# Router tail reordered on the tensor engine, gate transposes moved to another PSUM bank, and one weight split on the scalar engine made later

A Trainium2 kernel in raw Bass, reviewed for correctness before it was run.

## The reference

~~~python
import math
import jax, jax.numpy as jnp
from jax import lax
import numpy as np
D_MODEL = 1024
BATCH = 1
SEQ = 256
DEPTH = 1
SSD_HEADS = 16
SSD_HEAD_DIM = 64
SSD_INNER = SSD_HEADS * SSD_HEAD_DIM
SSD_GROUPS = 2
SSD_STATE = 128
SSD_CONV = 4
SSD_CHUNK = 128
CONV_CH = SSD_INNER + 2 * SSD_GROUPS * SSD_STATE
SB_HEADS = 8
SB_HEAD_DIM = 64
SB_INNER = SB_HEADS * SB_HEAD_DIM
SB_BLOCK = 128
N_BRANCH = 2
MEM_LEN = 256
XA_HEADS = 4
XA_HEAD_DIM = 128
XA_INNER = XA_HEADS * XA_HEAD_DIM
N_EXPERTS = 32
TOP_K = 4
D_FF = D_MODEL
SWIGLU_LIMIT = 7.0
SWIGLU_ALPHA = 1.702
MOE_BLOCK = 256
EPS = 1e-6
SPLIT_Z = SSD_INNER
SPLIT_XBC = SPLIT_Z + CONV_CH
SPLIT_DT = SPLIT_XBC + SSD_HEADS
SPLIT_Q = SPLIT_DT + SB_INNER
SPLIT_K = SPLIT_Q + SB_INNER
SPLIT_V = SPLIT_K + SB_INNER
N_IN = SPLIT_V + N_BRANCH * D_MODEL
kernel_name = "hybrid_ssd_stickbreak_moe_block"
def rms_norm(x, g):
    xf = x.astype(jnp.float32)
    y = xf * lax.rsqrt(jnp.mean(xf * xf, axis=-1, keepdims=True) + EPS)
    return (y * g.astype(jnp.float32)).astype(x.dtype)
def causal_dwconv(u, w, b):
    c = u.shape[-1]
    y = lax.conv_general_dilated(u, w[:, None, :].astype(u.dtype), window_strides=(1,),
                                 padding=[(SSD_CONV - 1, 0)],
                                 dimension_numbers=('NWC', 'WIO', 'NWC'),
                                 feature_group_count=c)
    return y + b
def segsum(a):
    t = a.shape[-1]
    cs = jnp.cumsum(a, axis=-1)
    diff = cs[..., :, None] - cs[..., None, :]
    mask = jnp.tril(jnp.ones((t, t), dtype=bool))
    return jnp.where(mask, diff, -jnp.inf)
def ssd_chunked(xh, dt, a, bm, cm):
    bsz, s, h, p = xh.shape
    g, n = bm.shape[-2:]
    r = h // g
    c = s // SSD_CHUNK
    l = SSD_CHUNK
    dtype = xh.dtype
    xdt = (xh * dt[..., None].astype(dtype)).reshape(bsz, c, l, g, r, p)
    da = (dt * a).reshape(bsz, c, l, g, r).transpose(0, 3, 4, 1, 2)
    da_cs = jnp.cumsum(da, axis=-1)
    bc = bm.reshape(bsz, c, l, g, n)
    cc = cm.reshape(bsz, c, l, g, n)
    lmat = jnp.exp(segsum(da)).astype(dtype)
    cb = jnp.einsum('bclgn,bcsgn->bgcls', cc, bc)
    y_diag = jnp.einsum('bgrcls,bcsgrp->bclgrp', cb[:, :, None] * lmat, xdt)
    decay_states = jnp.exp(da_cs[..., -1:] - da_cs).astype(dtype)
    xw = xdt * decay_states.transpose(0, 3, 4, 1, 2)[..., None]
    states = jnp.einsum('bclgn,bclgrp->bcgrpn', bc, xw)
    chunk_tot = jnp.pad(da_cs[..., -1], ((0, 0), (0, 0), (0, 0), (1, 0)))
    decay_chunk = jnp.exp(segsum(chunk_tot)).astype(dtype)
    states0 = jnp.concatenate([jnp.zeros_like(states[:, :1]), states], axis=1)
    new_states = jnp.einsum('bgrzc,bcgrpn->bzgrpn', decay_chunk, states0)
    states_in = new_states[:, :-1]
    out_decay = jnp.exp(da_cs).astype(dtype).transpose(0, 3, 4, 1, 2)[..., None]
    y_off = jnp.einsum('bclgn,bcgrpn->bclgrp', cc, states_in) * out_decay
    return (y_diag + y_off).reshape(bsz, s, h, p)
def ssd_mixer(z, xbc_raw, dt_raw, conv_w, conv_b, dt_bias, a_log, d_skip, g_norm):
    bsz, s, _ = z.shape
    xbc = jax.nn.silu(causal_dwconv(xbc_raw, conv_w, conv_b))
    xs = xbc[..., :SSD_INNER]
    bm = xbc[..., SSD_INNER:SSD_INNER + SSD_GROUPS * SSD_STATE].reshape(bsz, s, SSD_GROUPS, SSD_STATE)
    cm = xbc[..., SSD_INNER + SSD_GROUPS * SSD_STATE:].reshape(bsz, s, SSD_GROUPS, SSD_STATE)
    xh = xs.reshape(bsz, s, SSD_HEADS, SSD_HEAD_DIM)
    dt = jax.nn.softplus(dt_raw.astype(jnp.float32) + dt_bias.astype(jnp.float32))
    a = -jnp.exp(a_log.astype(jnp.float32))
    y = ssd_chunked(xh, dt, a, bm, cm) + xh * d_skip[:, None]
    y = y.reshape(bsz, s, SSD_INNER) * jax.nn.silu(z)
    yg = rms_norm(y.reshape(bsz, s, SSD_GROUPS, SSD_INNER // SSD_GROUPS),
                  g_norm.reshape(SSD_GROUPS, SSD_INNER // SSD_GROUPS))
    return yg.reshape(bsz, s, SSD_INNER)
def stick_breaking_attention(q, k, v):
    bsz, s, h, dh = q.shape
    nb = s // SB_BLOCK
    scale = dh ** -0.5
    kt = k.transpose(0, 2, 1, 3)
    vt = v.transpose(0, 2, 1, 3)
    qb = q.reshape(bsz, nb, SB_BLOCK, h, dh).transpose(1, 0, 3, 2, 4)
    key_pos = jnp.arange(s)
    def block(args):
        q_blk, i = args
        q_pos = i * SB_BLOCK + jnp.arange(SB_BLOCK)
        logits = jnp.einsum('bhtd,bhsd->bhts', q_blk, kt).astype(jnp.float32) * scale
        mask = key_pos[None, :] < q_pos[:, None]
        log_beta = jax.nn.log_sigmoid(logits)
        log_stay = jnp.where(mask, jax.nn.log_sigmoid(-logits), 0.0)
        rev = lax.cumsum(log_stay, axis=3, reverse=True)
        after = jnp.concatenate([rev[..., 1:], jnp.zeros_like(rev[..., :1])], axis=-1)
        w = jnp.where(mask, jnp.exp(log_beta + after), 0.0)
        return jnp.einsum('bhts,bhsd->bthd', w.astype(vt.dtype), vt)
    out = lax.map(block, (qb, jnp.arange(nb)))
    return out.transpose(1, 0, 2, 3, 4).reshape(bsz, s, h * dh)
def memory_cross_attention(hn, memn, w_xq, w_xkv, w_xo):
    bsz, s, _ = hn.shape
    m = memn.shape[1]
    q = (hn @ w_xq).reshape(bsz, s, XA_HEADS, XA_HEAD_DIM)
    kv = memn @ w_xkv
    k = kv[..., :XA_INNER].reshape(bsz, m, XA_HEADS, XA_HEAD_DIM)
    v = kv[..., XA_INNER:].reshape(bsz, m, XA_HEADS, XA_HEAD_DIM)
    logits = jnp.einsum('bthd,bmhd->bhtm', q, k).astype(jnp.float32) * (XA_HEAD_DIM ** -0.5)
    p = jax.nn.softmax(logits, axis=-1).astype(v.dtype)
    o = jnp.einsum('bhtm,bmhd->bthd', p, v).reshape(bsz, s, XA_INNER)
    return o @ w_xo
def moe_ffn(hn, w_router, b_router, w_gu, b_gu, w_down, b_down):
    bsz, s, d = hn.shape
    t = bsz * s
    n_assign = t * TOP_K
    hf = hn.reshape(t, d)
    logits = (hf @ w_router + b_router).astype(jnp.float32)
    top_v, top_i = lax.top_k(logits, TOP_K)
    gate = jax.nn.softmax(top_v, axis=-1)
    e_flat = top_i.reshape(-1)
    tok_flat = jnp.arange(n_assign, dtype=jnp.int32) // TOP_K
    g_flat = gate.reshape(-1)
    order = jnp.argsort(e_flat)
    e_sorted = e_flat[order]
    tok_sorted = tok_flat[order]
    g_sorted = g_flat[order]
    counts = jnp.bincount(e_flat, length=N_EXPERTS)
    padded = (counts + MOE_BLOCK - 1) // MOE_BLOCK * MOE_BLOCK
    start = jnp.cumsum(counts) - counts
    pend = jnp.cumsum(padded)
    pstart = pend - padded
    rank = jnp.arange(n_assign, dtype=jnp.int32) - start[e_sorted]
    dest = pstart[e_sorted] + rank
    n_blocks = -(-n_assign // MOE_BLOCK) + N_EXPERTS
    n_rows = n_blocks * MOE_BLOCK
    row_tok = jnp.full((n_rows,), t, dtype=jnp.int32).at[dest].set(tok_sorted)
    row_gate = jnp.zeros((n_rows,), jnp.float32).at[dest].set(g_sorted)
    blk_start = jnp.arange(n_blocks) * MOE_BLOCK
    blk_expert = jnp.minimum(jnp.searchsorted(pend, blk_start, side='right'), N_EXPERTS - 1)
    xin = jnp.take(hf, row_tok, axis=0, mode='fill', fill_value=0).reshape(n_blocks, MOE_BLOCK, d)
    def expert_block(args):
        xb, e = args
        gu = xb @ w_gu[e] + b_gu[e]
        g_lin = jnp.minimum(gu[..., :D_FF], SWIGLU_LIMIT)
        u_lin = jnp.clip(gu[..., D_FF:], -SWIGLU_LIMIT, SWIGLU_LIMIT)
        act = g_lin * jax.nn.sigmoid(SWIGLU_ALPHA * g_lin) * (u_lin + 1.0)
        return act @ w_down[e] + b_down[e]
    yb = lax.map(expert_block, (xin, blk_expert)).reshape(n_rows, d)
    y = jnp.zeros((t, d), hn.dtype).at[row_tok].add(yb * row_gate[:, None].astype(yb.dtype), mode='drop')
    return y.reshape(bsz, s, d)
def setup_inputs(seed: int = 0) -> dict:
    key = jax.random.key(seed)
    ks = jax.random.split(key, 32)
    f32 = jnp.float32
    nrm = lambda k, shp, sc: jax.random.normal(k, shp, f32) * sc
    gain = lambda k, shp: 1.0 + 0.02 * jax.random.normal(k, shp, f32)
    u = jax.random.uniform(ks[5], (DEPTH, SSD_HEADS), f32)
    dt0 = jnp.exp(u * (math.log(0.1) - math.log(0.001)) + math.log(0.001))
    return {
        "x": nrm(ks[0], (BATCH, SEQ, D_MODEL), 1.0),
        "mem": nrm(ks[1], (BATCH, MEM_LEN, D_MODEL), 1.0),
        "g_mix": gain(ks[2], (DEPTH, D_MODEL)),
        "w_in": nrm(ks[3], (DEPTH, D_MODEL, N_IN), D_MODEL ** -0.5),
        "conv_w": nrm(ks[4], (DEPTH, SSD_CONV, CONV_CH), SSD_CONV ** -0.5),
        "conv_b": nrm(ks[6], (DEPTH, CONV_CH), 0.01),
        "dt_bias": dt0 + jnp.log(-jnp.expm1(-dt0)),
        "a_log": jnp.log(jax.random.uniform(ks[7], (DEPTH, SSD_HEADS), f32, 1.0, 16.0)),
        "d_skip": 1.0 + 0.1 * jax.random.normal(ks[8], (DEPTH, SSD_HEADS), f32),
        "g_ssd": gain(ks[9], (DEPTH, SSD_INNER)),
        "w_ssd_out": nrm(ks[10], (DEPTH, SSD_INNER, D_MODEL), SSD_INNER ** -0.5),
        "w_sb_out": nrm(ks[11], (DEPTH, SB_INNER, D_MODEL), SB_INNER ** -0.5),
        "w_out": nrm(ks[12], (DEPTH, D_MODEL, D_MODEL), D_MODEL ** -0.5),
        "g_xattn": gain(ks[13], (DEPTH, D_MODEL)),
        "g_mem": gain(ks[14], (DEPTH, D_MODEL)),
        "w_xq": nrm(ks[15], (DEPTH, D_MODEL, XA_INNER), D_MODEL ** -0.5),
        "w_xkv": nrm(ks[16], (DEPTH, D_MODEL, 2 * XA_INNER), D_MODEL ** -0.5),
        "w_xo": nrm(ks[17], (DEPTH, XA_INNER, D_MODEL), XA_INNER ** -0.5),
        "g_moe": gain(ks[18], (DEPTH, D_MODEL)),
        "w_router": nrm(ks[19], (DEPTH, D_MODEL, N_EXPERTS), D_MODEL ** -0.5),
        "b_router": nrm(ks[20], (DEPTH, N_EXPERTS), 0.01),
        "w_gu": nrm(ks[21], (DEPTH, N_EXPERTS, D_MODEL, 2 * D_FF), D_MODEL ** -0.5),
        "b_gu": nrm(ks[22], (DEPTH, N_EXPERTS, 2 * D_FF), 0.01),
        "w_down": nrm(ks[23], (DEPTH, N_EXPERTS, D_FF, D_MODEL), D_FF ** -0.5),
        "b_down": nrm(ks[24], (DEPTH, N_EXPERTS, D_MODEL), 0.01),
        "g_final": gain(ks[25], (D_MODEL,)),
    }
def reference(x, mem, g_mix, w_in, conv_w, conv_b, dt_bias, a_log, d_skip, g_ssd, w_ssd_out,
              w_sb_out, w_out, g_xattn, g_mem, w_xq, w_xkv, w_xo, g_moe, w_router, b_router,
              w_gu, b_gu, w_down, b_down, g_final):
    bsz, s, _ = x.shape
    h = x
    for i in range(DEPTH):
        n = rms_norm(h, g_mix[i])
        proj = n @ w_in[i]
        z = proj[..., :SPLIT_Z]
        xbc = proj[..., SPLIT_Z:SPLIT_XBC]
        dt_raw = proj[..., SPLIT_XBC:SPLIT_DT]
        q = proj[..., SPLIT_DT:SPLIT_Q].reshape(bsz, s, SB_HEADS, SB_HEAD_DIM)
        k = proj[..., SPLIT_Q:SPLIT_K].reshape(bsz, s, SB_HEADS, SB_HEAD_DIM)
        v = proj[..., SPLIT_K:SPLIT_V].reshape(bsz, s, SB_HEADS, SB_HEAD_DIM)
        gates = jax.nn.sigmoid(proj[..., SPLIT_V:])
        y_ssd = ssd_mixer(z, xbc, dt_raw, conv_w[i], conv_b[i], dt_bias[i], a_log[i],
                          d_skip[i], g_ssd[i]) @ w_ssd_out[i]
        y_sb = stick_breaking_attention(q, k, v) @ w_sb_out[i]
        merged = gates[..., :D_MODEL] * y_ssd + gates[..., D_MODEL:] * y_sb
        h = h + merged @ w_out[i]
        h = h + memory_cross_attention(rms_norm(h, g_xattn[i]), rms_norm(mem, g_mem[i]),
                                       w_xq[i], w_xkv[i], w_xo[i])
        h = h + moe_ffn(rms_norm(h, g_moe[i]), w_router[i], b_router[i], w_gu[i], b_gu[i],
                        w_down[i], b_down[i])
    return rms_norm(h, g_final)
_drawn_inputs = setup_inputs
def setup_inputs(seed=0):
    import zlib
    import numpy as np
    out = dict(_drawn_inputs(seed))
    spreads = {}
    factors = {'g_xattn': 6.092,
     'g_mem': 4.963,
     'b_gu': 44.394,
     'b_down': 51.048,
     'g_final': 7.864,
     'g_moe': 5.246,
     'b_router': 6.565}
    for name, (base, spread) in spreads.items():
        noise = np.random.default_rng([zlib.crc32(name.encode()), seed]).standard_normal(out[name].shape)
        drawn = base * np.exp(spread * noise) if base else spread * noise
        out[name] = __import__('jax').numpy.asarray(drawn.astype(out[name].dtype))
    for name, factor in factors.items():
        out[name] = (out[name] * factor).astype(out[name].dtype)
    return out
~~~

## The kernel before

This version passed the check below.

Parts that the change does not touch are left out, as marked.

~~~python
from contextlib import ExitStack
import numpy as np
import concourse.bass as bass
from concourse import mybir
F32 = mybir.dt.float32
F32R = mybir.dt.float32r
BF16 = mybir.dt.bfloat16
U32 = mybir.dt.uint32
I32 = mybir.dt.int32
ALU = mybir.AluOpType
ACT = mybir.ActivationFunctionType
AX = mybir.AxisListType
P = 128
D = 1024
T = 256
TB = T // P
KD = D // P
EPS = 1e-6
H_SSD, PD, NST, GRP = 16, 64, 128, 2
CONV = 4
NCB = (D + 2 * GRP * NST) // P
H_SB, DH = 8, 64
SB_IN = H_SB * DH
H_XA, DX = 4, 128
NE, TOPK, FF = 32, 4, 1024
LIM, ALPHA = 7.0, 1.702
COL_Z, COL_XBC = 0, D
COL_DT = COL_XBC + NCB * P
COL_Q = COL_DT + H_SSD
COL_K = COL_Q + SB_IN
COL_V = COL_K + SB_IN
COL_G = COL_V + SB_IN
RING = 12
RING_MOE = 16
CH = 2048
SW = 512
SLOTS = 64
GE = 4
BODY = 8
NIT = NE // BODY
NPASS = T // SLOTS
GROUPS = NPASS * NE // GE
TABW = (GROUPS + 1) * GE
EXP_CH = KD + FF // P // 2
# ... lines 45 to 59 left out
STRIPES = stripes()
FIRST = {}
for _n, _s in enumerate(STRIPES):
    FIRST.setdefault(_s[0], _n)
CHUNKS = [(n, c) for n, st in enumerate(STRIPES) for c in range(st[3] // 4)]
CHUNKS.remove((FIRST["xv"], 1))
CHUNKS.insert(CHUNKS.index((FIRST["xq"], 1)) + 1, (FIRST["xv"], 1))
CHUNK_AT = {c: i for i, c in enumerate(CHUNKS)}
FRONT_CH = len(CHUNKS)
EMPTIED = sorted(range(len(STRIPES)), key=lambda n: CHUNK_AT[(n, STRIPES[n][3] // 4 - 1)])
def emptied(n):
    if STRIPES[n][0] == "xbc":
        return "tap", 8 * (n + 1)
    before = EMPTIED[:EMPTIED.index(n) + 1]
    return STRIPES[n][5], sum(STRIPES[i][5] == STRIPES[n][5] and STRIPES[i][0] != "xbc" for i in before)
def products_done(n):
    return CHUNK_AT[(n, STRIPES[n][3] // 4 - 1)] + 1
SPLIT_CH = 2 * FIRST["ssd_out"]
SPLIT = 3
RING_SPLIT = RING - 2 * SPLIT - 1
LAST = FRONT_CH - RING
# ... lines 81 to 94 left out
STEP_CH = BODY * EXP_CH
# ... lines 96 to 98 left out
NORMED = [1, 3, 5, 7, 8, 9]
SQUARED = {"x": 1, "y": 5, "mem": 7, "h1": 8, "h2": 9, "final": 10}
ROW_MIX, ROW_XATTN, ROW_MEM, ROW_MOE, ROW_SSD = 0, KD, 2 * KD, 3 * KD, 4 * KD
ROW_CW = 5 * KD
ROW_CB = ROW_CW + CONV * NCB
ROWS = ROW_CB + NCB
def build(nc, x, mem, g_mix, w_in, conv_w, conv_b, dt_bias, a_log, d_skip, g_ssd, w_ssd_out,
# ... lines 106 to 110 left out
    with ctx:
        def sb(name, shape, dt=F32):
            return ctx.enter_context(nc.sbuf_tensor(name, shape, dt))
        def sem(name):
            return ctx.enter_context(nc.semaphore(name))
# ... lines 116 to 163 left out
        gate_d = sb("gate_d", [P, TB, NE])
        gateT = sb("gateT", [NE, TB, P])
        cnt_f = sb("cnt_f", [P, 1])
        cnt_i = sb("cnt_i", [P, 1], I32)
# ... lines 168 to 187 left out
        SBC = 3 * P
# ... lines 189 to 200 left out
        bgu = xcf[0:NE, 0:2 * FF]
        bdn = xcf[0:NE, 2 * FF:3 * FF]
        gfin = qT[:].rearrange("p a b -> p (a b)")
        xgT = [xs[:].rearrange("p b d -> p (b d)").rearrange("p (k s) -> p k s", k=KD),
# ... lines 205 to 220 left out
        ps = ctx.enter_context(nc.psum_tensor("ps", [P, 8, 512], F32))
        x_in, prm_in, dtw_in, mem_in, late_in, moe_in, gf_in = map(
            sem, ("x_in", "prm_in", "dtw_in", "mem_in", "late_in", "moe_in", "gf_in"))
        slot_full = [sem(f"slot_full{i}") for i in range(RING_MOE)]
        chunk_used = sem("chunk_used")
# ... lines 226 to 234 left out
        tap_out, conv_done, silu_done = sem("tap_out"), sem("conv_done"), sem("silu_done")
        stripe_out = {"act": sem("stripe_out_act"), "dve": sem("stripe_out_dve"), "tap": tap_out}
        dt_proj, dt_raw, dt_exp, dt_log, a_ready, da_ready = map(
            sem, ("dt_proj", "dt_raw", "dt_exp", "dt_log", "a_ready", "da_ready"))
# ... lines 239 to 248 left out
        xa_lg, xa_max, xa_exp, xa_prob, xa_tr, xa_trout, xa_o, xa_oout = map(
            sem, ("xa_lg", "xa_max", "xa_exp", "xa_prob", "xa_tr", "xa_trout", "xa_o", "xa_oout"))
        rt_done, rt_max, rt_exp, rt_mask, rk_done, rk_ready, gt_out = map(
            sem, ("rt_done", "rt_max", "rt_exp", "rt_mask", "rk_done", "rk_ready", "gt_out"))
        hot_ready, gathered, gather_out = sem("hot_ready"), sem("gathered"), sem("gather_out")
        gl_ready, gu_read, sg_ready, act_ready = map(
# ... lines 255 to 262 left out
        LO_DVE = 2
        def low_part(eng, ops, name, m):
            eng.wait_ge(slot_full[slot(m)], filled(m))
            eng.wait_ge(hi_ready, m + 1)
            ops.tensor_tensor(w_lo[:, m % SPLIT, :], ring_slot(m), w_hi[:, m % SPLIT, :],
                              ALU.subtract).then_inc(lo_ready[name], 1)
        def overflow_cond(eng):
# ... lines 270 to 313 left out
        def _(pool):
# ... lines 315 to 323 left out
            roots = [0]
            nc.gpsimd.memset(ident[:], 0.0).then_inc(consts, 1)
            nc.gpsimd.memset(ones[:], 1.0).then_inc(consts, 1)
            nc.gpsimd.memset(nones[:], -1.0).then_inc(consts, 1)
            nc.gpsimd.memset(mhalf[:], -0.5).then_inc(consts, 1)
            pool.wait_ge(consts, 4)
            nc.gpsimd.affine_select(out=ident[:], in_=ident[:], compare_op=ALU.not_equal, fill=1.0, base=0,
                                    pattern=[[-1, P]], channel_multiplier=1).then_inc(consts, 1)
            root("x", 0, 2, D, 1)
            for dst, src, pat, cm, op in ((u_incl, ones, 1, -1, ALU.is_ge), (u_strict, ones, 1, -1, ALU.is_gt),
                                          (l_strict, ones, -1, 1, ALU.is_gt), (nl_incl, nones, -1, 1, ALU.is_ge)):
                nc.gpsimd.affine_select(out=dst[:], in_=src[:], compare_op=op, fill=0.0, base=0,
                                        pattern=[[pat, P]], channel_multiplier=cm).then_inc(consts, 1)
# ... lines 337 to 344 left out
            for c in range(0, TABW, NE):
                w = min(NE, TABW - c)
                nc.gpsimd.tensor_copy(identx[:, c:c + w], ident[0:NE, 0:w]).then_inc(consts, 1)
            pool.dma_start(wr[:], w_router[0].rearrange("(k p) n -> p k n", p=P)).then_inc(late_in, 16)
            pool.dma_start(brt[:], b_router[0].partition_broadcast(P)).then_inc(late_in, 16)
# ... lines 350 to 359 left out
            pool.wait_ge(sb_o, 4)
            pool.dma_start(bgu, b_gu[0]).then_inc(moe_in, 16)
            pool.dma_start(bdn, b_down[0]).then_inc(moe_in, 16)
            root("mem", 2, 2, D)
            pool.wait_ge(chunk_used, products_done(FIRST["sb_out"] + 2))
            pool.dma_start(gfin, g_final.partition_broadcast(P)).then_inc(gf_in, 16)
            root("h1", 8, 2, D, 2)
            root("h2", 10, 2, D, 3)
            root("final", 12, 2, D, 4)
        N_CONST = 5 + 4 + 2 + -(-TABW // NE)
        @block.tensor
        def _(pe):
            mm = nc.tensor.matmul
            def chunk(m):
                pe.wait_ge(slot_full[slot(m)], filled(m))
                return ring_slot(m).rearrange("p (k n) -> p k n", k=4)
            def stripe(n, src, parts=(0, 1), tr=None):
                _, _, _, kt, layout, _ = STRIPES[n]
                b0 = 2 * (n % 2)
                if n >= 2 and parts[0] == 0:
                    eng, count = emptied(n - 2)
                    pe.wait_ge(stripe_out[eng], count)
                if tr is not None and parts[0] == 0:
                    pe.wait_ge(tr_out, 4 * tr + 2)
# ... lines 384 to 390 left out
            def pairs(m, src):
# ... lines 392 to 394 left out
                pe.wait_ge(lo_ready[eng], m + 1 - (0 if m < LO_DVE else LO_DVE))
                hi, lo = (w[:, m % SPLIT, :].rearrange("p (k n) -> p k n", k=4) for w in (w_hi, w_lo))
                return [(hi, xT_hi), (lo, xT_hi), (hi, xT_lo)]
            def channel_products(n, src, c, b0):
                passes = pairs(CHUNK_AT[(n, c)], src)
                for cb in range(4):
                    for k in range(4):
                        for q, (w, a) in enumerate(passes):
                            i = mm(ps[:, b0 + cb // 2, (cb % 2) * T:(cb % 2 + 1) * T],
                                   w[:, k, cb * P:(cb + 1) * P], a[:, 4 * c + k, :],
                                   start=(c == 0 and k == 0 and q == 0 and cb % 2 == 0),
                                   stop=(c == 1 and k == 3 and q == len(passes) - 1), skip_group_check=True)
                i.then_inc(chunk_used, 1)
            def token_products(n, src, c, b0):
# ... lines 409 to 416 left out
            def transposes(n, src):
                for half in range(2):
                    for b in range(TB):
# ... lines 420 to 423 left out
                        for k in range(4):
                            i = nc.tensor.transpose(ps[:, 4 + 2 * b + half, k * P:(k + 1) * P],
                                                    src[:, b, (4 * half + k) * P:(4 * half + k + 1) * P], ident[:])
                        i.then_inc(tr_done, 1)
            pe.wait_ge(prm_in, 16 * 7)
            pe.wait_ge(consts, 9)
            nc.tensor.transpose(ps[:, 3, 0:ROWS], prow[:], ident[0:ROWS, 0:ROWS]).then_inc(pt_done, 1)
            transposes(TR_X, xn)
            pe.wait_ge(xlo_ready, 2)
# ... lines 433 to 453 left out
            def xs_transposes(half):
                if half:
                    pe.wait_ge(xs_out, 2)
                for b in range(TB):
                    for k in range(4):
                        i = nc.tensor.transpose(ps[:, 6 + b, k * P:(k + 1) * P],
                                                xcT[:, 4 * half + k, b * P:(b + 1) * P], ident[:])
                i.then_inc(xs_tr, 1)
            xs_transposes(0)
# ... lines 463 to 465 left out
            for g in range(GRP):
                i = nc.tensor.transpose(ps[:, 4, g * P:(g + 1) * P], xcT[:, 8 + g, 0:P], ident[:])
            i.then_inc(xs_tr, 1)
            def seg(j):
# ... lines 470 to 513 left out
            def sb_logits(i):
# ... lines 515 to 521 left out
                for e in range(2):
                    r = slice(64 * e, 64 * e + 64)
                    mm(ps[:, b0 + e, 0:T], kT[r, i, 0:P], qT[r, i, :], start=True, stop=False,
                       skip_group_check=True)
                    j = mm(ps[:, b0 + e, T:SBC], kT[r, i, P:T], qT[r, i, P:T], start=False, stop=False,
                           skip_group_check=True)
                j.then_inc(sb_lg, 1)
            def sb_stay(i):
                b0 = 4 + 2 * (i % 2)
                pe.wait_ge(sb_sp, i + 1)
                for e in range(2):
                    s = sp[i % 2][:, e, :]
                    mm(ps[:, b0 + e, 0:T], nl_incl[:], s[:, 0:T], start=False, stop=False, skip_group_check=True)
                    mm(ps[:, b0 + e, T:SBC], nl_incl[:], s[:, T:SBC], start=False, stop=False,
                       skip_group_check=True)
                    j = mm(ps[:, b0 + e, P:T], nones[:], s[:, T:SBC], start=False, stop=True,
                           skip_group_check=True)
                j.then_inc(sb_acc, 1)
            def sb_values(i):
                b0 = 4 + 2 * (i % 2)
                pe.wait_ge(sb_wm, i + 1)
                for e in range(2):
                    hd = 2 * i + e
                    o = ps[64 * e:64 * e + 64, b0, :]
                    mm(o[:, 0:T], v[:, 0, hd * DH:(hd + 1) * DH], wsb[i % 2][:, e, 0:T], start=True, stop=False,
                       skip_group_check=True)
                    j = mm(o[:, P:T], v[:, 1, hd * DH:(hd + 1) * DH], wsb[i % 2][:, e, T:SBC], start=False,
                           stop=True, skip_group_check=True)
                j.then_inc(sb_o, 1)
            sb_logits(0)
# ... lines 552 to 582 left out
            stripe(FIRST["xq"], nT, tr=TR_H1)
            pe.wait_ge(stripe_out["act"], emptied(FIRST["xq"])[1])
            for hd in range(H_XA):
                for b in range(TB):
                    i = mm(ps[:, 4 + hd, b * T:(b + 1) * T], xqT[:, hd, b * P:(b + 1) * P], xkT[:, hd, :],
                           start=True, stop=True)
                i.then_inc(xa_lg, 1)
            stripe(FIRST["xv"], memT, parts=(1,))
            pe.wait_ge(stripe_out["act"], emptied(FIRST["xv"])[1])
            for hd in range(H_XA):
                pe.wait_ge(xa_prob, hd + 1)
                for mb in range(TB):
                    for b in range(TB):
                        i = nc.tensor.transpose(ps[:, 4 + hd, mb * T + b * P:mb * T + (b + 1) * P],
                                                prob[:, 2 * hd + b, mb * P:(mb + 1) * P], ident[:])
                i.then_inc(xa_tr, 1)
            for hd in range(H_XA):
                pe.wait_ge(xa_trout, hd + 1)
                if hd == 0:
                    pe.wait_ge(xa_trout, 2)
                for mb in range(TB):
                    i = mm(ps[:, 4 + hd // 2, (hd % 2) * T:(hd % 2 + 1) * T], xv[:, mb, hd * DX:(hd + 1) * DX],
                           probT[:, hd, mb, :], start=(mb == 0), stop=(mb == TB - 1))
                if hd % 2:
                    i.then_inc(xa_o, 1)
            pe.wait_ge(xa_oout, 2)
            for n in range(2):
                stripe(FIRST["xo"] + n, oT)
            transposes(TR_H2, hn2)
            pe.wait_ge(tr_out, 24)
            pe.wait_ge(late_in, 32)
            for b in range(TB):
                for k in range(KD):
                    i = mm(ps[:, 4, b * NE:(b + 1) * NE], nT[:, k, b * P:(b + 1) * P], wr[:, k, :],
                           start=(k == 0), stop=(k == KD - 1))
            i.then_inc(rt_done, 1)
            pe.wait_ge(rt_mask, 2)
            mm(ps[:, 5, 0:NE], u_strict[:], mask[:, 0, :], start=True, stop=True)
            mm(ps[:, 5, NE:2 * NE], ones[:], mask[:, 0, :], start=True, stop=False)
            mm(ps[:, 5, NE:2 * NE], u_strict[:], mask[:, 1, :], start=False, stop=True)
            mm(ps[:, 5, 2 * NE:3 * NE], ones[:], mask[:, 0, :], start=True, stop=False)
            mm(ps[:, 5, 2 * NE:3 * NE], ones[:], mask[:, 1, :], start=False, stop=True)
            for b in range(TB):
                i = nc.tensor.transpose(ps[0:NE, 6, b * P:(b + 1) * P], gate_d[:, b, :], ident[:])
            i.then_inc(rk_done, 1)
            pe.wait_ge(gt_out, 1)
            pe.wait_ge(moe_in, 32)
            pe.wait_ge(stripe_out["dve"], emptied(FIRST["xo"] + 1)[1])
            for b in range(TB):
                for half in range(2):
                    mm(ps[:, 2 * b + half, :], gateT[:, b, :], bdn[:, half * 512:(half + 1) * 512],
                       start=True, stop=False, skip_group_check=True)
            def gather(k0, bank=7):
                for k in range(2):
                    for b in range(TB):
                        i = mm(ps[:, bank, k * T:(k + 1) * T], hn2[:, b, (k0 + k) * P:(k0 + k + 1) * P],
                               onehot[:, b, :, :].rearrange("p e s -> p (e s)"), start=(b == 0), stop=(b == 1))
                i.then_inc(gathered, 1)
            pe.wait_ge(hot_ready, 1)
            for k0 in range(0, KD, 2):
                if k0 >= 4:
                    pe.wait_ge(gather_out, k0 // 2 - 1)
                gather(k0, 7 - k0 // 2 % 2)
            def combine(done=comb_done, each=False):
                for b in range(TB):
                    if b and each:
                        i.then_inc(done, 1)
                    for half in range(2):
                        r = slice(64 * half, 64 * half + 64)
                        i = mm(ps[:, 2 * b + half, :], hotT[r, b, :], yb[r, :], start=False, stop=False,
                               skip_group_check=True)
                i.then_inc(done, 1)
            def experts(it):
                for j in range(BODY):
                    n = it * BODY + j
                    xg = xgT[j // GE]
                    if j % GE == 0:
                        pe.wait_ge(hot_ready, it * 2 + (j // GE + 2))
                        pe.wait_ge(gather_out, it * 8 + (4 * (j // GE) + 4))
                    for q in range(2):
                        for half in range(2):
                            mm(ps[64 * half:64 * half + 64, 4 + q, :], sel[:, j % GE, :],
                               bgu[:, q * FF + half * 512:q * FF + half * 512 + 512],
                               start=True, stop=False, skip_group_check=True)
                    for k in range(KD):
                        m = FRONT_CH + j * EXP_CH + k
                        pe.wait_ge(slot_full[slot(m)], it * (16 * STEP_CH // RING_MOE) + filled(m))
                        w = ring_slot(m)
                        for q in range(2):
                            for half in range(2):
                                i = mm(ps[64 * half:64 * half + 64, 4 + q, :],
                                       xg[:, k, (j % GE) * SLOTS:(j % GE + 1) * SLOTS],
                                       w[:, q * FF + half * 512:q * FF + half * 512 + 512],
                                       start=False, stop=(k == KD - 1), skip_group_check=True)
                        i.then_inc(chunk_used, 1)
                    pe.wait_ge(yb_ready, n + 1)
                    combine()
                    gather(2 * (j % GE))
                    for b in range(TB):
                        i = nc.tensor.transpose(ps[:, 6, b * P:(b + 1) * P],
                                                gatehot[:, b, j % GE].rearrange("p u s -> p (u s)"),
                                                ident[:])
                    i.then_inc(ht_done, 1)
                    pe.wait_ge(gather_out, it * 8 + (j + 5))
                    pe.wait_ge(act_ready, n + 1)
                    for c in range(4):
                        i = nc.tensor.transpose(ps[:, 7, c * P:(c + 1) * P], actv[:, c * P:(c + 1) * P], ident[:])
                    i.then_inc(at_done, 1)
                    pe.wait_ge(ht_out, n + 1)
                    pe.wait_ge(at_out, n + 1)
                    for k in range(FF // P):
# ... lines 694 to 698 left out
                        for half in range(2):
                            i = mm(ps[64 * half:64 * half + 64, 6, :], actT[:, c, fh * 64:fh * 64 + 64],
                                   w[:, k % 2, half * 512:(half + 1) * 512],
                                   start=(k == 0), stop=(k == FF // P - 1), skip_group_check=True)
                        if k % 2:
                            i.then_inc(chunk_used, 1)
# ... lines 705 to 707 left out
                with pe.Fori(1, NPASS) as p_:
                    with pe.Fori(0, NIT) as g:
                        experts(p_ * NIT + g)
            pe.wait_ge(yb_last, 1)
            combine(y_done, each=True)
        @block.scalar
        def _(act):
            af = nc.scalar.activation
            count = [0]
            def step(ins):
                count[0] += 1
                ins.then_inc(act_step, 1)
                act.wait_ge(act_step, count[0])
            sq = [0]
            def squares(src, c0):
                if sq[0]:
                    act.wait_ge(sq_done, sq[0])
                sq[0] += 1
                af(junk[:, 0:src.shape[1]], src, ACT.Square, accum_out=ss[:, c0:c0 + 1]).then_inc(sq_done, 1)
            split = [0]
            def splits_to(last):
                for m in range(split[0], min(last + 1, SPLIT_CH)):
                    if m >= SPLIT:
                        act.wait_ge(chunk_used, m - SPLIT + 1)
                    act.wait_ge(slot_full[slot(m)], filled(m))
                    af(w_hi[:, m % SPLIT, :], ring_slot(m), ACT.Copy).then_inc(hi_ready, 1)
                    split[0] = m + 1
            def normalise(dst, src, c0, rstds):
                act.wait_ge(rstd, rstds)
                af(dst[:, 0, :], src[:, 0, :], ACT.Copy, scale=ss[:, c0:c0 + 1]).then_inc(normed_act, 1)
            def empty(n, func=ACT.Copy, scale=1.0):
                name, _, _, _, layout, _ = STRIPES[n]
                b0, i = 2 * (n % 2), n - FIRST[name]
                splits_to(products_done(n) + SPLIT - 2)
                act.wait_ge(chunk_used, products_done(n))
                splits_to(products_done(n) + SPLIT - 1)
                src = ps[:, b0:b0 + 2, :]
                if layout == "channel":
                    src = src.rearrange("p b (c t) -> p (b c) t", t=T)
                    dst = {"q": qT, "k": kT, "xk": xkT, "xq": xqT}[name][:, 0:4, :]
                else:
                    dst = {"v": lambda: v[:, :, :], "xv": lambda: xv,
                           "z": lambda: z[:, :, i * SW:(i + 1) * SW],
                           "gate": lambda: gates[:, :, i * SW:(i + 1) * SW]}[name]()
                return af(dst, src, func, scale=scale).then_inc(stripe_out["act"], 1)
            act.wait_ge(consts, 5)
            act.wait_ge(x_in, 16)
            squares(h[:, 0, :], 0)
            normalise(xn, h, 0, 1)
            splits_to(0)
            for half in range(2):
                act.wait_ge(tr_out, 2 * half + 2)
                af(xT_hi[:, 4 * half:4 * half + 4, :], nT[:, 4 * half:4 * half + 4, :],
                   ACT.Copy).then_inc(xhi_ready, 1)
            splits_to(2)
            act.wait_ge(pad_zero, 1)
            act.wait_ge(pcol_ready, 1)
            for n in range(3):
                splits_to(products_done(n) + SPLIT - 2)
                act.wait_ge(chunk_used, products_done(n))
                splits_to(products_done(n) + SPLIT - 1)
                for cb in range(4):
                    c = 4 * n + cb
                    src = ps[:, 2 * (n % 2) + cb // 2, (cb % 2) * T:(cb % 2 + 1) * T]
                    af(xpad[:, c, 3:], src, ACT.Copy).then_inc(tap_out, 1)
                    af(xcT[:, c, :], src, ACT.Identity, bias=pcol[:, ROW_CB + c:ROW_CB + c + 1],
                       scale=pcol[:, ROW_CW + 3 * NCB + c:ROW_CW + 3 * NCB + c + 1]).then_inc(tap_out, 1)
            act.wait_ge(dtw_in, 64)
            act.wait_ge(dt_raw, 2)
            af(dt4[:, 2], dt4[:, 1], ACT.Exp, scale=-1.0).then_inc(dt_exp, 1)
            act.wait_ge(dt_exp, 1)
            af(dt4[:, 3], dt4[:, 2], ACT.Ln, bias=1.0).then_inc(dt_log, 1)
            af(head_rows[:, 1, :], head_rows[:, 1, :], ACT.Exp).then_inc(a_ready, 1)
            for n in range(3):
                act.wait_ge(conv_done, 4 * n + 4)
                af(xcT[:, 4 * n:4 * n + 4, :], xcT[:, 4 * n:4 * n + 4, :], ACT.Silu).then_inc(silu_done, 1)
                if n == 1:
                    splits_to(9)
            empty(FIRST["q"], scale=DH ** -0.5)
            act.wait_ge(cs_done, 1)
            af(dt4[:, 6:8].rearrange("p a b h -> p (a b h)"), ps[:, 4, 32:96], ACT.Exp).then_inc(cs_exp, 1)
            empty(FIRST["k"])
            def xs_copy(half):
                act.wait_ge(xs_tr, half + 1)
                for b in range(TB):
                    af(xs[:, b, half * 512:(half + 1) * 512], ps[:, 6 + b, :], ACT.Copy).then_inc(xs_out, 1)
            xs_copy(0)
            empty(FIRST["v"])
            xs_copy(1)
            act.wait_ge(xs_tr, 3)
            af(btok[:].rearrange("p g n -> p (g n)"), ps[:, 4, 0:GRP * NST], ACT.Copy).then_inc(xs_out, 1)
            def seg_exp(j):
                act.wait_ge(seg_done, j + 1)
                if j >= 2:
                    act.wait_ge(g_ready, j - 1)
                af(efac[:, j % 2, :], ps[:, 6 + j % 2, :], ACT.Exp).then_inc(e_ready, 1)
            for j in range(4):
                seg_exp(j)
                if j == 1:
                    splits_to(14)
            empty(FIRST["z"])
            for j in range(4, 8):
                seg_exp(j)
                if j == 5:
                    splits_to(16)
            empty(FIRST["z"] + 1)
            act.wait_ge(st_done, 1)
            act.wait_ge(seg_done, 8)
            af(s0, ps[:, 6:8, :], ACT.Copy).then_inc(st_out, 1)
            splits_to(19)
            empty(FIRST["gate"])
            def sb_softplus(pair):
                for i in pair:
                    act.wait_ge(sb_lg, i + 1)
                    if i == 0:
                        act.wait_ge(cb_done, 1)
                        act.wait_ge(yoff_done, 1)
                    if i >= 2:
# ... lines 826 to 829 left out
                for i in pair:
                    af(sp[i % 2], sp[i % 2], ACT.Exp, scale=-1.0).then_inc(act_step, 1)
                count[0] += 2
                act.wait_ge(act_step, count[0])
# ... lines 834 to 838 left out
            sb_softplus((0, 1))
            splits_to(21)
            act.wait_ge(stripe_out["act"], emptied(FIRST["z"] + 1)[1])
            af(z, z, ACT.Silu).then_inc(silu_z, 1)
            sb_weights(0)
            sb_weights(1)
            empty(FIRST["gate"] + 1)
            act.wait_ge(y_full, 1)
            for b in range(TB):
                for g in range(GRP):
                    squares(xs[:, b, g * 512:(g + 1) * 512], 4 + 2 * b + g)
            splits_to(23)
            sb_softplus((2, 3))
            empty(FIRST["gate"] + 2)
            sb_weights(2)
            sb_weights(3)
            act.wait_ge(mem_in, 16)
            for b in range(TB):
                squares(memx[:, b, :], 2 + b)
            empty(FIRST["gate"] + 3)
            act.wait_ge(stripe_out["act"], emptied(FIRST["gate"] + 3)[1])
            for half in range(2):
                af(gates[:, half, :], gates[:, half, :], ACT.Sigmoid).then_inc(gate_sig, 1)
            empty(FIRST["xk"])
            act.wait_ge(stripe_out["dve"], emptied(FIRST["out"] + 1)[1])
            squares(h[:, 0, :], 8)
            normalise(hn1, h, 8, 4)
            empty(FIRST["xq"], scale=DX ** -0.5)
            for hd in range(H_XA):
                act.wait_ge(xa_max, hd + 1)
                for b in range(TB):
                    u = 2 * hd + b
                    af(prob[:, u, :], ps[:, 4 + hd, b * T:(b + 1) * T], ACT.Exp, bias=xas[:, 0, u:u + 1],
                       accum_out=xas[:, 1, u:u + 1]).then_inc(xa_exp, 1)
            empty(FIRST["xv"])
            for hd in range(H_XA):
                act.wait_ge(xa_tr, hd + 1)
                af(probT[:, hd].rearrange("p m t -> p (m t)"), ps[:, 4 + hd, :], ACT.Copy).then_inc(xa_trout, 1)
            for i in range(2):
                act.wait_ge(xa_o, i + 1)
                af(oT[:, 2 * i:2 * i + 2, :].rearrange("p h t -> p (h t)"), ps[:, 4 + i, :],
                   ACT.Copy).then_inc(xa_oout, 1)
            act.wait_ge(stripe_out["dve"], emptied(FIRST["xo"] + 1)[1])
            squares(h[:, 0, :], 10)
            normalise(hn2, h, 10, 5)
            act.wait_ge(rt_max, 1)
            for b in range(TB):
                af(g4[:, b, :], top8[:, b, 0:TOPK], ACT.Exp, bias=rsm[:, b:b + 1],
                   accum_out=rsm[:, 2 + b:3 + b]).then_inc(rt_exp, 1)
            act.wait_ge(rk_done, 1)
            af(gateT[:].rearrange("p b t -> p (b t)"), ps[0:NE, 6, 0:T], ACT.Copy).then_inc(gt_out, 1)
            def experts(it):
                for j in range(BODY):
                    n = it * BODY + j
                    act.wait_ge(gl_ready, n + 1)
                    af(sg, gl, ACT.Sigmoid, scale=ALPHA).then_inc(sg_ready, 1)
                    act.wait_ge(ht_done, n + 1)
                    af(hotT.rearrange("p b t -> p (b t)"), ps[:, 6, 0:2 * P], ACT.Copy).then_inc(ht_out, 1)
                    act.wait_ge(at_done, n + 1)
                    af(actT.rearrange("p c s -> p (c s)"), ps[:, 7, :], ACT.Copy).then_inc(at_out, 1)
            with act.Fori(0, NIT) as g:
                experts(g)
            with act.If(overflow_cond(act)):
                with act.Fori(1, NPASS) as p_:
                    with act.Fori(0, NIT) as g:
                        experts(p_ * NIT + g)
            act.wait_ge(h_full, 1)
            squares(h[:, 0, :], 12)
        @block.vector
        def _(dve):
            V = nc.vector
            count = [0]
            def step(ins):
                count[0] += 1
                ins.then_inc(dve_step, 1)
                dve.wait_ge(dve_step, count[0])
            def squares(dst, src, c0):
                V.tensor_tensor_reduce(out=dst[:, 1, :], in0=src[:, 1, :], in1=src[:, 1, :], scale=1.0, scalar=0.0,
                                       op0=ALU.mult, op1=ALU.add,
                                       accum_out=ss[:, c0 + 1:c0 + 2]).then_inc(sq_dve, 1)
            def normalise(dst, src, c0, blocks=(1,)):
# ... lines 920 to 1101 left out
            for n in range(2):
                c = slice(n * SW, (n + 1) * SW)
                s = FIRST["ssd_out"] + 2 * n
                dve.wait_ge(chunk_used, products_done(s))
                V.tensor_tensor(merged[:, :, c], ps[:, 2 * (s % 2):2 * (s % 2) + 2, :], gates[:, :, c],
                                ALU.mult).then_inc(stripe_out["dve"], 1)
                s += 1
                dve.wait_ge(chunk_used, products_done(s))
                V.tensor_tensor(scr2[:], ps[:, 2 * (s % 2):2 * (s % 2) + 2, :],
                                gates[:, :, D + n * SW:D + (n + 1) * SW], ALU.mult).then_inc(stripe_out["dve"], 1)
                dve.wait_ge(stripe_out["dve"], 2 * n + 2)
                i = V.tensor_tensor(merged[:, :, c], merged[:, :, c], scr2[:], ALU.add)
                i.then_inc(normed, 1)
# ... lines 1115 to 1117 left out
            def add_stripes(name):
                for n in range(2):
                    s = FIRST[name] + n
                    hc = h[:, :, n * SW:(n + 1) * SW]
                    dve.wait_ge(chunk_used, products_done(s))
                    V.tensor_tensor(hc, ps[:, 2 * (s % 2):2 * (s % 2) + 2, :], hc,
                                    ALU.add).then_inc(stripe_out["dve"], 1)
                dve.wait_ge(stripe_out["dve"], emptied(FIRST[name] + 1)[1])
            add_stripes("out")
            squares(hn1, h, 8)
# ... lines 1128 to 1134 left out
            for hd in range(H_XA):
# ... lines 1136 to 1138 left out
                V.tensor_tensor(prob[:, u, :], prob[:, u, :], xas[:, 2, u].unsqueeze(2).broadcast_to([P, TB, T]),
                                ALU.mult).then_inc(xa_prob, 1)
            add_stripes("xo")
            squares(hn2, h, 10)
            dve.wait_ge(rstd, 5)
# ... lines 1144 to 1154 left out
            step(V.tensor_tensor(oh4, iota_e[:].unsqueeze(1).unsqueeze(1).broadcast_to([P, TB, TOPK, NE]),
                                 idxf[:].unsqueeze(3).broadcast_to([P, TB, TOPK, NE]), ALU.is_equal))
            V.tensor_reduce(mask[:], oh4.rearrange("p b j e -> p b e j"), AX.X, ALU.add).then_inc(rt_mask, 1)
            dve.wait_ge(rt_exp, 2)
            step(V.reciprocal(rsm[:, 4:4 + TB], rsm[:, 2:2 + TB]))
            step(V.tensor_tensor(g4[:], g4[:], rsm[:, 4:4 + TB].unsqueeze(2).broadcast_to([P, TB, TOPK]), ALU.mult))
            step(V.tensor_tensor(ohg, oh4, g4[:].unsqueeze(3).broadcast_to([P, TB, TOPK, NE]), ALU.mult))
            V.tensor_reduce(gate_d[:], ohg.rearrange("p b j e -> p b e j"), AX.X, ALU.add).then_inc(rt_mask, 1)
            dve.wait_ge(rt_mask, 2)
            dve.wait_ge(rk_done, 1)
            r0 = rankx[:, :, 0:NE]
            step(V.scalar_tensor_tensor(out=r0, in0=ps[:, 5, 0:TB * NE].rearrange("p (b e) -> p b e", b=TB),
                                        scalar=1.0, in1=mask[:], op0=ALU.add, op1=ALU.mult))
            step(V.tensor_scalar(r0, r0, -1.0, None, ALU.add))
            iota_b = iota_s[:].unsqueeze(1).broadcast_to([P, GE, SLOTS])
# ... lines 1170 to 1186 left out
            for p_ in range(NPASS):
                c = slice(p_ * NE, (p_ + 1) * NE)
                if p_:
                    step(V.tensor_scalar(rankx[:, :, c], r0, -float(SLOTS * p_), None, ALU.add))
                step(V.tensor_copy(gatex[:, :, c], gate_d[:]))
            step(V.memset(hotT, 0.0))
            V.memset(yb, 0.0).then_inc(yb_ready, 1)
# ... lines 1194 to 1248 left out
_INS = ["x", "mem", "g_mix", "w_in", "conv_w", "conv_b", "dt_bias", "a_log", "d_skip", "g_ssd", "w_ssd_out",
        "w_sb_out", "w_out", "g_xattn", "g_mem", "w_xq", "w_xkv", "w_xo", "g_moe", "w_router", "b_router",
        "w_gu", "b_gu", "w_down", "b_down", "g_final"]
def kernel(**inputs):
    import concourse.bacc as bacc
    from concourse.bass_utils import run_bass_kernel_spmd
    nc = bacc.Bacc("TRN2", target_bir_lowering=False, num_devices=1)
    arrays, args = {}, []
    for name in _INS:
        a = np.ascontiguousarray(inputs[name])
        arrays[f"in_{name}"] = a
        args.append(nc.dram_tensor(f"in_{name}", a.shape, mybir.dt.from_np(a.dtype), kind="ExternalInput").ap())
    args.append(nc.dram_tensor("out_h", (1, T, D), F32, kind="ExternalOutput").ap())
# ... lines 1262 to 1265 left out
~~~

## The change

The rank matmuls need only `mask`, so they start at the first `rt_mask` increment and run while the vector engine is still forming the gates. The gate transposes go to PSUM bank 4, so the first token gathers in banks 7 and 6 no longer wait for the scalar engine to copy `gateT`. The down-bias matmuls move behind those gathers. In the front part, the scalar engine empties the `v` stripe without first splitting one more weight chunk, and a later `splits_to(14)` does that split.

~~~diff
--- before.py
+++ after.py
@@ -615,24 +615,18 @@
                 for k in range(KD):
                     i = mm(ps[:, 4, b * NE:(b + 1) * NE], nT[:, k, b * P:(b + 1) * P], wr[:, k, :],
                            start=(k == 0), stop=(k == KD - 1))
             i.then_inc(rt_done, 1)
-            pe.wait_ge(rt_mask, 2)
+            pe.wait_ge(rt_mask, 1)
             mm(ps[:, 5, 0:NE], u_strict[:], mask[:, 0, :], start=True, stop=True)
             mm(ps[:, 5, NE:2 * NE], ones[:], mask[:, 0, :], start=True, stop=False)
             mm(ps[:, 5, NE:2 * NE], u_strict[:], mask[:, 1, :], start=False, stop=True)
             mm(ps[:, 5, 2 * NE:3 * NE], ones[:], mask[:, 0, :], start=True, stop=False)
-            mm(ps[:, 5, 2 * NE:3 * NE], ones[:], mask[:, 1, :], start=False, stop=True)
-            for b in range(TB):
-                i = nc.tensor.transpose(ps[0:NE, 6, b * P:(b + 1) * P], gate_d[:, b, :], ident[:])
+            mm(ps[:, 5, 2 * NE:3 * NE], ones[:], mask[:, 1, :], start=False, stop=True).then_inc(rk_done, 1)
+            pe.wait_ge(rt_mask, 2)
+            for b in range(TB):
+                i = nc.tensor.transpose(ps[0:NE, 4, b * P:(b + 1) * P], gate_d[:, b, :], ident[:])
             i.then_inc(rk_done, 1)
-            pe.wait_ge(gt_out, 1)
-            pe.wait_ge(moe_in, 32)
-            pe.wait_ge(stripe_out["dve"], emptied(FIRST["xo"] + 1)[1])
-            for b in range(TB):
-                for half in range(2):
-                    mm(ps[:, 2 * b + half, :], gateT[:, b, :], bdn[:, half * 512:(half + 1) * 512],
-                       start=True, stop=False, skip_group_check=True)
             def gather(k0, bank=7):
                 for k in range(2):
                     for b in range(TB):
                         i = mm(ps[:, bank, k * T:(k + 1) * T], hn2[:, b, (k0 + k) * P:(k0 + k + 1) * P],
@@ -642,8 +636,15 @@
             for k0 in range(0, KD, 2):
                 if k0 >= 4:
                     pe.wait_ge(gather_out, k0 // 2 - 1)
                 gather(k0, 7 - k0 // 2 % 2)
+            pe.wait_ge(gt_out, 1)
+            pe.wait_ge(moe_in, 32)
+            pe.wait_ge(stripe_out["dve"], emptied(FIRST["xo"] + 1)[1])
+            for b in range(TB):
+                for half in range(2):
+                    mm(ps[:, 2 * b + half, :], gateT[:, b, :], bdn[:, half * 512:(half + 1) * 512],
+                       start=True, stop=False, skip_group_check=True)
             def combine(done=comb_done, each=False):
                 for b in range(TB):
                     if b and each:
                         i.then_inc(done, 1)
@@ -734,14 +735,15 @@
                     split[0] = m + 1
             def normalise(dst, src, c0, rstds):
                 act.wait_ge(rstd, rstds)
                 af(dst[:, 0, :], src[:, 0, :], ACT.Copy, scale=ss[:, c0:c0 + 1]).then_inc(normed_act, 1)
-            def empty(n, func=ACT.Copy, scale=1.0):
+            def empty(n, func=ACT.Copy, scale=1.0, ahead=True):
                 name, _, _, _, layout, _ = STRIPES[n]
                 b0, i = 2 * (n % 2), n - FIRST[name]
                 splits_to(products_done(n) + SPLIT - 2)
                 act.wait_ge(chunk_used, products_done(n))
-                splits_to(products_done(n) + SPLIT - 1)
+                if ahead:
+                    splits_to(products_done(n) + SPLIT - 1)
                 src = ps[:, b0:b0 + 2, :]
                 if layout == "channel":
                     src = src.rearrange("p b (c t) -> p (b c) t", t=T)
                     dst = {"q": qT, "k": kT, "xk": xkT, "xq": xqT}[name][:, 0:4, :]
@@ -791,9 +793,9 @@
                 act.wait_ge(xs_tr, half + 1)
                 for b in range(TB):
                     af(xs[:, b, half * 512:(half + 1) * 512], ps[:, 6 + b, :], ACT.Copy).then_inc(xs_out, 1)
             xs_copy(0)
-            empty(FIRST["v"])
+            empty(FIRST["v"], ahead=False)
             xs_copy(1)
             act.wait_ge(xs_tr, 3)
             af(btok[:].rearrange("p g n -> p (g n)"), ps[:, 4, 0:GRP * NST], ACT.Copy).then_inc(xs_out, 1)
             def seg_exp(j):
@@ -884,10 +886,10 @@
             act.wait_ge(rt_max, 1)
             for b in range(TB):
                 af(g4[:, b, :], top8[:, b, 0:TOPK], ACT.Exp, bias=rsm[:, b:b + 1],
                    accum_out=rsm[:, 2 + b:3 + b]).then_inc(rt_exp, 1)
-            act.wait_ge(rk_done, 1)
-            af(gateT[:].rearrange("p b t -> p (b t)"), ps[0:NE, 6, 0:T], ACT.Copy).then_inc(gt_out, 1)
+            act.wait_ge(rk_done, 2)
+            af(gateT[:].rearrange("p b t -> p (b t)"), ps[0:NE, 4, 0:T], ACT.Copy).then_inc(gt_out, 1)
             def experts(it):
                 for j in range(BODY):
                     n = it * BODY + j
                     act.wait_ge(gl_ready, n + 1)
~~~

## The check

The check is the build for the chip, then a run in the instruction-level simulator with its race detector on. The run must end, and the outputs must be finite and agree with the reference within bounds. The ways it can end:

A. it passes
B. a data race: two accesses to the same memory (SBUF, PSUM or DRAM) that nothing orders, a PSUM bank conflict among them
C. a semaphore race: a wait that different increments can meet, or an increment or clear that is not ordered with a wait and can change what the wait sees
D. deadlock or hang: instructions wait on each other for ever, whether the build finds the cycle, the simulator stops, or the run times out
E. NaN or inf turns up in an output or on the way
F. wrong values: finite, but they differ from the reference by more than the check allows
G. a read of memory that was never written or still holds another tile's data, or an access out of bounds
H. the build refuses the kernel: no space, an operand or instruction that the hardware rules do not allow, or a check of the builder such as low-precision accumulation
I. the chip stops the program with an error

## The review, before the run

**`rt_mask` and the rank matmuls.** The vector engine increments `rt_mask` first on the reduce into `mask` and then on the reduce into `gate_d`. At `pe.wait_ge(rt_mask, 1)` the mask is complete, and the five bank 5 matmuls read only `mask`, `u_strict` and `ones`. During the new overlap the vector engine writes `rsm`, `g4`, `ohg` and `gate_d`, none of which these matmuls read. The transposes still stand behind `pe.wait_ge(rt_mask, 2)`.

**`rk_done`.** It now rises twice, both times from the tensor engine: 1 at the last rank matmul and 2 at the last gate transpose. Matmuls complete in program order, so value 1 can only mean that bank 5 is done. The vector engine's `dve.wait_ge(rk_done, 1)` precedes its read of `ps[:, 5, 0:TB * NE]`, which is enough. The scalar engine needs the transposes and was raised to `rk_done, 2`. No other wait on this semaphore is visible.

**Bank 4.** It held the router logits. The vector engine consumes them before `mask` exists, so the wait for `rt_mask` 2 orders those reads before the transposes overwrite the bank. Both router groups closed with `stop=(k == KD - 1)`. The scalar engine then reads `ps[0:NE, 4, 0:T]`, all of which the two transposes wrote. The next writer is the `sel`/`bgu` matmul in `experts`, after `pe.wait_ge(gt_out, 1)` in tensor program order. No collision remains.

**Banks 6 and 7.** The gathers use 7, 6, 7, 6. The earlier contents, the `TR_H2` transposes, are released by `pe.wait_ge(tr_out, 24)`. Reuse waits for `gather_out` 1 and 2. Bank 6 no longer holds gate data, so dropping the `gt_out` wait before the gathers is safe.

**Banks 0–3.** The bias matmuls keep their three waits and remain ahead of the first `combine()`, which accumulates with `start=False`. They increment nothing, so no semaphore count changes with their place. `gateT` has its own allocation. `bdn` is a view of `xcf` and is now read after the gathers, so the vector writes of the gather evacuation (`xgT[0]`) are no longer ordered after this read. That matters only if that view overlaps `xcf[0:NE, 2*FF:3*FF]`. `xgT[0]` lies in `xs`; the views of `hotT` and `yb` are not shown.

**Cycle check, router.** The transposes need `rt_mask` 2, which needs `rt_exp` 2, which the scalar engine issues before its `rk_done` wait. The gathers need `hot_ready` and `gather_out`, neither of which visibly needs `gt_out`. No cycle appears.

**The deferred split.** `v` is stripe 5, so its `products_done` is 12. `empty(v)` still calls `splits_to(13)`, covering both chunks of the first `z` stripe (12 and 13). Previously it also split chunk 14; now `splits_to(14)` after `seg_exp(1)` does. That split needs `chunk_used >= 12`, already met, and the chunk's DMA. Order within `w_hi` and the count of `hi_ready` stay the same.

A hang would need the tensor engine to want chunk 14 before it issues `seg(1)`. Chunk 14 is the first half of the second `z` stripe. Chunk 15 is split only in `empty(FIRST["z"])`, after `seg_exp(3)`, so the tensor code must already place that stripe's second half behind segment 3. Taking its first half before segment 1 would be odd.

The low part of chunk 14 is merely delayed with `hi_ready`. That would matter only if its engine then owed something needed by the first two segments.

**Numerics.** Operands and the accumulation order into banks 0–3 are unchanged: bias first, then the combines.

**Least trusted place.** The deferred chunk 14 split against the hidden tensor order around `seg`, followed by the hidden views that might share bytes with `bdn`.

Chances: A 87%, B 5%, C 1%, D 4%, E 0.5%, F 1%, G 0.5%, H 0.5%, I 0.5%.

Forecast: A

## The result

The version passed the check.

## Which parts matter

Each of these was run through the same check:

- the change without its part at lines 624 to 634 (from `mm(ps[:, 5, 2 * NE:3 * NE], ones[:], mask[:, 1, :], start=False, stop=`) of the kernel before: failed with a data race ("RaceCondition: Single-core race (core 0) / WRITE(gate_d) without proper synchronization with prior op READ(gate_d) which is PE instruction #1299, but this WRITE is only synchronized with PE instructions through #1293. / Prior Instruction I-3344 :  PE Matmult out=[dt.float32@ps_set+3072:[[4096, 32], [1, 128]]] in=[dt.float32@ident_set:[[128, 128], [1, 128]], dt.float32@gate_d_set:[[64, 128], [1, 32]]] start_tensor_calc=True stop_tensor_calc=True is_transpose=True tile_size=(128, 32) tile_position=(0, 0) ")
- the change without its part at lines 646 to 646 (from `def combine(done=comb_done, each=False):`) of the kernel before: failed with a data race ("RaceCondition: Single-core race (core 0) / READ(xcT) without proper synchronization with prior op WRITE(xcT) that updates moe_in to 16, but this READ only waited on moe_in >= 0. The prior op is SDMA packets on SWDGE queue 0 (qPoolDynamic) engines 0,1,2,3,4,5,6,7,8,9,10,11,12,13,14,15 (#7 on engine 0). / Prior Instruction I-1867 :  PL DMACopy wait:S[sb_o]>=4 out=[dt.float32@xcT_set:[[3072, 32], [1, 2048]]] in=[dt.float32@in_b_gu_set:[[2048, 32], [1, 2048]]] queue=qPoolDynamic mode=Copy oob_is_err=True cce_op=AluOpType.bypass single_packet=False ant_dge_pr")
- the change without its part at lines 795 to 889 (from `empty(FIRST["v"])`) of the kernel before: failed with a data race ("PsumBankConflict: PSUM bank conflict (core 0): PE WRITE(ps) and the earlier Activation READ(ps) both use PSUM bank 6, partitions 0-31, and nothing orders them: the earlier instruction is Activation instruction #131 and engine PE is only synchronized with Activation instructions through #130. Two engines may not access one 2048-byte PSUM bank within the same 32-partition quadrant at the same time, reads included and whether or not their bytes overlap (here partitions 0-31 on Activation and 0-127 on PE): the bank is one single-ported RAM per partition and ")

## Why

**Gate transposes against `gate_d`.** The rank matmuls now start at `pe.wait_ge(rt_mask, 1)`, while the vector engine is still forming `gate_d`. The later `pe.wait_ge(rt_mask, 2)` keeps the transposes behind that write.

The run without lines 624 to 634 kept the wait at 1 and lost the second wait. It failed with "WRITE(gate_d) without proper synchronization with prior op READ(gate_d) which is PE instruction #1299". The write was synchronised "only" through PE #1293. Five rank matmuls and then the first transpose follow the router matmul that raises `rt_done`, so #1293 fits that matmul and #1299 fits the first transpose.

That version also raised `rk_done` only once while the scalar engine waited for 2. The race came first, so the hang this suggests was not run.

**Banks 4 and 6.** The first gathers use banks 7 and 6 and no longer wait for `gt_out`. They are safe because the transposes and the copy both moved to bank 4: `af(gateT..., ps[0:NE, 4, 0:T])` behind `act.wait_ge(rk_done, 2)`.

The run without lines 795 to 889 put the copy back on bank 6 at `rk_done` 1, and it failed with a bank 6 conflict. The Activation read covers "partitions 0-31", which fits the `ps[0:NE, 6, 0:T]` copy with `NE` = 32. The PE write covers 0-127, which fits a gather. PE knew the scalar engine through #130 and the read was #131. This fits `rt_exp` 2, which reaches PE through the vector engine and `rt_mask`, with `gateT` as the next scalar instruction.

Bank 4 itself has an order on both sides. The logits are consumed before `mask` exists, so `rt_mask` 2 covers them. The next writer, the `sel`/`bgu` matmul, follows `pe.wait_ge(gt_out, 1)` on the same engine.

**`rk_done` counts.** Both increments come from the tensor engine, the first on the last bank 5 matmul and the second on the last transpose. The Trainium skill's "TensorE: Matmul & The Clock Gate" page states that matmuls finish in program order. So `dve.wait_ge(rk_done, 1)` means the ranks are complete, and 2 means the transposes are.

**`moe_in`.** The moved block still runs before `experts`. It carries the wait that `bgu` needs as well as `bdn`: nothing else in the shown tensor code waits for that DMA. Without the insert at line 646 the check reported "READ(xcT) without proper synchronization" with the `b_gu` DMA, and "this READ only waited on moe_in >= 0". The four bias matmuls were missing there too; the wrong sums that would follow were not run, because the race came first.

**Deferred split.** Taking `v` as stripe 5, `empty(FIRST["v"], ahead=False)` stops after chunk 13. The existing `splits_to(14)` after `seg_exp(1)`, which had nothing left to do before, now splits chunk 14. The order of splits is unchanged, and chunk 14's `chunk_used >= 12` is already met by `empty`'s own wait.

**What the runs do not settle.** Lines 795 to 889 were reverted as one part, and the bank conflict accounts for that failure. `ahead=False` was therefore never tested alone. The kernel before passed with the earlier split, so nothing suggests it is needed for correctness. The views behind `hotT` and `yb` are left out; only the pass says that they do not collide with the later read of `bdn`.

## On a chip

The pass shows that the accesses are ordered in the simulator's model, and on a chip the new order leans on `rk_done` being attached to matmuls that complete in program order, as the TensorE skill page states. Whether the earlier rank matmuls and gathers save time is shown by nothing here. The code runs its second expert loop only under `overflow_cond`, and nothing shown tells whether the check's inputs entered that branch.

## The review in hindsight

The forecast was right. The deciding step was pairing each moved wait with its new holder: `rk_done` 1 for the ranks, `rk_done` 2 for the scalar copy, and bank 4 with `rt_mask` 2 before it and `gt_out` 1 after it. Two of the three reverted runs broke at the `gate_d` and bank 6 orders that the review had named.

One real gap remains. The review said that the bias matmuls "keep their three waits and remain ahead of the first `combine()`", and beside them named `bdn`, `gateT` and banks 0–3 but not `bgu`. In the shown code, `pe.wait_ge(moe_in, 32)` is also the tensor engine's only wait for the `b_gu` DMA before the `bgu` read in `experts`, which starts ahead of any `combine()`. The run without the insert failed on a read of the bytes that the `b_gu` DMA wrote, which fits that matmul. Comparing the two `moe_in` DMAs with their readers would have shown it.

The least trusted place, chunk 14, was reasoned fairly, but no run isolates it.

## What to carry to other kernels

When a wait is lowered so that part of a sequence starts sooner, find every later instruction that relied on the old value and give it its own wait; the transposes here raced as soon as theirs was missing. When a PSUM producer changes bank, move its reader with it and check which semaphore value the reader now needs; a reader left on the old bank can collide with that bank's next writer. When a block of waits moves, list every buffer those waits cover, because a wait beside one reader may be the only guard of another further down.
